# Gate projection work moved from the attention filler to the projection phase, with the filler pacing reset

A Trainium2 kernel in Tile, reviewed for correctness before it was run.

## The reference

~~~python
import math
import jax, jax.numpy as jnp
from jax import lax
import numpy as np
D_MODEL = 1024
BATCH = 1
SEQ = 1024
DEPTH = 1
CHUNK = 64
HEAD_DIM = 64
N_HEADS_A = 8
N_HEADS_B = 8
WIDTH_A = N_HEADS_A * HEAD_DIM
WIDTH_B = N_HEADS_B * HEAD_DIM
LEFT_CHUNKS = 8
BAND = (LEFT_CHUNKS + 1) * CHUNK
REL_CLIP = 256
N_REL = 2 * REL_CLIP + 1
SB_BLOCK = 128
D_FF = -(-8 * D_MODEL // (3 * 256)) * 256
IN_COLS = 3 * WIDTH_A + 3 * WIDTH_B + 2 * D_MODEL
DEEPNORM_ALPHA = (2 * DEPTH) ** 0.25
DEEPNORM_BETA = (8 * DEPTH) ** -0.25
LN_EPS = 1e-5
kernel_name = "hybrid_chunk_relbias_stickbreaking_deepnorm"
def layer_norm(x, g, b):
    xf = x.astype(jnp.float32)
    mu = jnp.mean(xf, axis=-1, keepdims=True)
    var = jnp.mean(jnp.square(xf - mu), axis=-1, keepdims=True)
    y = (xf - mu) * lax.rsqrt(var + LN_EPS) * g.astype(jnp.float32) + b.astype(jnp.float32)
    return y.astype(x.dtype)
def chunk_band_attention(q, k, v, rel_bias):
    B, S, H, dh = q.shape
    nc = S // CHUNK
    qc = q.reshape(B, nc, CHUNK, H, dh)
    pad = ((0, 0), (LEFT_CHUNKS * CHUNK, 0), (0, 0), (0, 0))
    kp = jnp.pad(k, pad).reshape(B, nc + LEFT_CHUNKS, CHUNK, H, dh)
    vp = jnp.pad(v, pad).reshape(B, nc + LEFT_CHUNKS, CHUNK, H, dh)
    kb = jnp.concatenate([kp[:, j:j + nc] for j in range(LEFT_CHUNKS + 1)], axis=2)
    vb = jnp.concatenate([vp[:, j:j + nc] for j in range(LEFT_CHUNKS + 1)], axis=2)
    scores = jnp.einsum('bcqhd,bckhd->bhcqk', qc, kb).astype(jnp.float32) / math.sqrt(dh)
    i = jnp.arange(CHUNK)[:, None]
    p = jnp.arange(BAND)[None, :]
    dist = LEFT_CHUNKS * CHUNK + i - p
    idx = jnp.clip(dist, -REL_CLIP, REL_CLIP) + REL_CLIP
    bias = rel_bias.astype(jnp.float32)[:, idx]
    valid = (jnp.arange(nc)[:, None] + jnp.arange(BAND)[None, :] // CHUNK - LEFT_CHUNKS) >= 0
    scores = scores + bias[None, :, None, :, :]
    scores = jnp.where(valid[None, None, :, None, :], scores, -jnp.inf)
    probs = jax.nn.softmax(scores, axis=-1).astype(v.dtype)
    out = jnp.einsum('bhcqk,bckhd->bcqhd', probs, vb)
    return out.reshape(B, S, H * dh)
def stick_breaking_attention(q, k, v):
    B, S, H, dh = q.shape
    nb = S // SB_BLOCK
    scale = 1.0 / math.sqrt(dh)
    qb = q.reshape(B, nb, SB_BLOCK, H, dh).transpose(1, 0, 2, 3, 4)
    key_pos = jnp.arange(S)
    def one_block(args):
        q_blk, blk = args
        z = jnp.einsum('bqhd,bshd->bhqs', q_blk, k).astype(jnp.float32) * scale
        t = blk * SB_BLOCK + jnp.arange(SB_BLOCK)
        causal = (key_pos[None, :] < t[:, None])[None, None]
        log_keep = jnp.where(causal, jax.nn.log_sigmoid(-z), 0.0)
        suffix = lax.cumsum(log_keep, axis=3, reverse=True) - log_keep
        log_w = jnp.where(causal, jax.nn.log_sigmoid(z) + suffix, -jnp.inf)
        w = jnp.exp(log_w).astype(v.dtype)
        return jnp.einsum('bhqs,bshd->bqhd', w, v)
    out = lax.map(one_block, (qb, jnp.arange(nb)))
    return out.transpose(1, 0, 2, 3, 4).reshape(B, S, H * dh)
def setup_inputs(seed: int = 0) -> dict:
    key = jax.random.key(seed)
    ks = jax.random.split(key, 16)
    D = D_MODEL
    x = jax.random.normal(ks[0], (BATCH, SEQ, D), jnp.float32)
    w_in = jax.random.normal(ks[1], (DEPTH, D, IN_COLS), jnp.float32) * D ** -0.5
    col_scale = jnp.concatenate([
        jnp.ones((2 * WIDTH_A,)), jnp.full((WIDTH_A,), DEEPNORM_BETA),
        jnp.ones((2 * WIDTH_B,)), jnp.full((WIDTH_B,), DEEPNORM_BETA),
        jnp.ones((2 * D,))]).astype(jnp.float32)
    w_in = w_in * col_scale
    b_gate = 0.01 * jax.random.normal(ks[2], (DEPTH, 2 * D), jnp.float32)
    rel_bias = 0.1 * jax.random.normal(ks[3], (DEPTH, N_HEADS_A, N_REL), jnp.float32)
    w_proj_a = jax.random.normal(ks[4], (DEPTH, WIDTH_A, D), jnp.float32) * WIDTH_A ** -0.5
    w_proj_b = jax.random.normal(ks[5], (DEPTH, WIDTH_B, D), jnp.float32) * WIDTH_B ** -0.5
    w_out = jax.random.normal(ks[6], (DEPTH, D, D), jnp.float32) * (D ** -0.5 * DEEPNORM_BETA)
    ln1_g = 1.0 + 0.02 * jax.random.normal(ks[7], (DEPTH, D), jnp.float32)
    ln1_b = 0.02 * jax.random.normal(ks[8], (DEPTH, D), jnp.float32)
    w_ffn_in = jax.random.normal(ks[9], (DEPTH, D, 2 * D_FF), jnp.float32) * D ** -0.5
    w_ffn_out = jax.random.normal(ks[10], (DEPTH, D_FF, D), jnp.float32) * (D_FF ** -0.5 * DEEPNORM_BETA)
    ln2_g = 1.0 + 0.02 * jax.random.normal(ks[11], (DEPTH, D), jnp.float32)
    ln2_b = 0.02 * jax.random.normal(ks[12], (DEPTH, D), jnp.float32)
    return {"x": x, "w_in": w_in, "b_gate": b_gate, "rel_bias": rel_bias,
            "w_proj_a": w_proj_a, "w_proj_b": w_proj_b, "w_out": w_out,
            "ln1_g": ln1_g, "ln1_b": ln1_b, "w_ffn_in": w_ffn_in,
            "w_ffn_out": w_ffn_out, "ln2_g": ln2_g, "ln2_b": ln2_b}
def reference(x, w_in, b_gate, rel_bias, w_proj_a, w_proj_b, w_out,
              ln1_g, ln1_b, w_ffn_in, w_ffn_out, ln2_g, ln2_b):
    B, S, D = x.shape
    split_pts = np.cumsum([WIDTH_A, WIDTH_A, WIDTH_A, WIDTH_B, WIDTH_B, WIDTH_B, D]).tolist()
    for l in range(DEPTH):
        h = x @ w_in[l]
        qa, ka, va, qb, kb, vb, ga, gb = jnp.split(h, split_pts, axis=-1)
        heads_a = lambda t: t.reshape(B, S, N_HEADS_A, HEAD_DIM)
        heads_b = lambda t: t.reshape(B, S, N_HEADS_B, HEAD_DIM)
        y_a = chunk_band_attention(heads_a(qa), heads_a(ka), heads_a(va), rel_bias[l]) @ w_proj_a[l]
        y_b = stick_breaking_attention(heads_b(qb), heads_b(kb), heads_b(vb)) @ w_proj_b[l]
        gate_a = jax.nn.sigmoid(ga + b_gate[l, :D])
        gate_b = jax.nn.sigmoid(gb + b_gate[l, D:])
        mix = (gate_a * y_a + gate_b * y_b) @ w_out[l]
        x = layer_norm(DEEPNORM_ALPHA * x + mix, ln1_g[l], ln1_b[l])
        gu = x @ w_ffn_in[l]
        g, u = jnp.split(gu, 2, axis=-1)
        ffn = (jax.nn.silu(g) * u) @ w_ffn_out[l]
        x = layer_norm(DEEPNORM_ALPHA * x + ffn, ln2_g[l], ln2_b[l])
    return x
_drawn_inputs = setup_inputs
def setup_inputs(seed=0):
    import zlib
    import numpy as np
    out = dict(_drawn_inputs(seed))
    spreads = {}
    factors = {'b_gate': 64.0,
     'rel_bias': 8.0,
     'w_proj_a': 3.309,
     'ln1_g': 2.749,
     'ln1_b': 2.86,
     'ln2_g': 7.991,
     'ln2_b': 8.159}
    for name, (base, spread) in spreads.items():
        noise = np.random.default_rng([zlib.crc32(name.encode()), seed]).standard_normal(out[name].shape)
        drawn = base * np.exp(spread * noise) if base else spread * noise
        out[name] = __import__('jax').numpy.asarray(drawn.astype(out[name].dtype))
    for name, factor in factors.items():
        out[name] = (out[name] * factor).astype(out[name].dtype)
    return out
~~~

## The kernel before

This version passed the check below.

~~~python
from contextlib import ExitStack
import numpy as np
import concourse.bacc as _bacc
import concourse.bass as bass
import concourse.tile as tile
from concourse import bass_utils, mybir
from concourse.masks import make_identity
from concourse._compat import with_exitstack
F32 = mybir.dt.float32
F32R = mybir.dt.float32r
AF = mybir.ActivationFunctionType
ALU = mybir.AluOpType
PSUM = bass.MemoryType.PSUM
DRAM = bass.MemoryType.DRAM
P = 128
S = 1024
D = 1024
KT = D // P
DH = 64
N_PAIR = 4
N_REL = 513
D_FF = 2816
NF = D_FF // P
NP2 = NF // 2
ORDER = (5, 1, 3, 6, 2, 7, 4)
ALPHA = 2.0 ** 0.25
EPS = 1e-5
BIG = 1e30
HW = 512
LO, HI = slice(0, HW), slice(HW, 2 * HW)
LAG = 2
LEAD = (5, 6, 6, 7, 8, 8, 9, 10, 10, 11, 12, 13)
FILL = (30.0, 66.0)
SLOTS = dict(bw=9, pt=4, yt=3, qs=2, kh=2, kl=2, v=2, gt=3, kp=4, op=8, xt=16)
BANKS = dict(mm=2, sc=2, tr=3, pv=1)
@with_exitstack
def hybrid_trunk_kernel(ctx: ExitStack, tc, x, xt, w_in, b_gate, rel_bias, w_proj,
                        w_out, ln1_g, ln1_b, w_ffn_in, w_ffn_out, ln2_g, ln2_b, out):
    nc = tc.nc
    cst = ctx.enter_context(tc.tile_pool(name="cst", bufs=1))
    sml = ctx.enter_context(tc.tile_pool(name="sml", bufs=4))
    ps = ctx.enter_context(tc.tile_pool(name="ps", bufs=1, space=PSUM))
    dr = ctx.enter_context(tc.tile_pool(name="dr", bufs=1, space=DRAM))
    pool = ctx.enter_context(tc.tile_pool(name="slots", bufs=1))
    def slot(tag, name, dtype=F32):
        return pool.tile([P, 1024], dtype, tag=tag, name=name, bufs=SLOTS[tag])
    turn_of = {}
    def cycle(tags, name, dtype=F32):
        turn_of[tags] = turn_of.get(tags, -1) + 1
        return slot(tags[turn_of[tags] % len(tags)], name, dtype)
    QKV = ("qs", "kh", "kl", "v")
    def bank(tag, name):
        return ps.tile([P, HW], F32, tag=tag, name=name, bufs=BANKS[tag])
    def dram(name, n):
        return [dr.tile([P, 1024], F32, name=f"{name}{i}") for i in range(n)]
    mm = nc.tensor.matmul
    tr = nc.tensor.transpose
    dma = nc.sync.dma_start
    ident = cst.tile([P, P], F32, name="ident")
    make_identity(nc, ident)
    neghalf = cst.tile([P, 1], F32, name="neghalf")
    nc.gpsimd.memset(neghalf, -0.5)
    bg = cst.tile([P, 16], F32, name="bg")
    q_dr = [dr.tile([2 * P, S], F32, name=f"q_dr{i}") for i in range(8)]
    k_dr = [dr.tile([2 * P, S], F32, name=f"k_dr{i}") for i in range(8)]
    v_dr = dram("v_dr", 16)
    y_dr = dram("y_dr", 8)
    g_dr = dram("g_dr", 16)
    m_dr = dram("m_dr", 8)
    x1_dr = dram("x1_dr", 8)
    left_dr = {(p, i): dr.tile([P, HW], F32, name=f"left_dr{p}_{i}")
               for i in range(NP2) for p in ORDER}
    rel_dr = dr.tile([8, 896], F32, name="rel_dr")
    def split(dst_h, dst_l, src):
        nc.scalar.copy(dst_h, src)
        nc.vector.tensor_tensor(dst_l, src, dst_h.bitcast(F32), ALU.subtract)
    def mm3(acc, pairs):
        n = len(pairs)
        i = 0
        for lh, ll, rh, rl in pairs:
            mm(acc, lh, rh, start=(i == 0), stop=False)
            mm(acc, lh, rl, start=False, stop=False)
            i += 1
            mm(acc, ll, rh, start=False, stop=(i == n))
    last_load = [None]
    def load_then(dst, src):
        last_load[0] = dma(dst, src).ins
    def prep_left(W, nm, src, tag="op"):
        L = W["L"] = slot("gt", f"wL{nm}")
        load_then(L, src)
        W["hl"] = split_w(L, f"wl{nm}", tag)
    def split_w(raw, nm, tag):
        h = slot(tag, f"{nm}h", F32R)
        l = slot(tag, f"{nm}l", F32R)
        split(h, l, raw)
        return h, l
    def prep_right(W, nm, src, tag, tag_a=None):
        sub = ALU.subtract
        L = W["L"]
        R = W["R"] = slot("gt", f"wR{nm}")
        load_then(R, src)
        ta = slot("kp", f"ta{nm}")
        tb = slot("kp", f"tb{nm}")
        nc.vector.tensor_tensor(ta[:, LO], R[:, LO], L[:, LO], sub)
        nc.vector.tensor_tensor(tb[:, LO], R[:, HI], ta[:, LO], sub)
        nc.vector.tensor_tensor(tb[:, HI], L[:, HI], tb[:, LO], sub)
        W["hb"] = split_w(tb, f"wb{nm}", tag)
        nc.vector.tensor_tensor(ta[:, HI], R[:, HI], R[:, LO], sub)
        W["ha"] = split_w(ta, f"wa{nm}", tag_a or tag)
    def prep_last(W, nm, tag):
        c = slot(tag, f"wc{nm}", F32R)
        split(c[:, LO], c[:, HI], W["R"][:, HI])
        W["c"] = c
    def product(acc, W, ops, p, first):
        if p == 3:
            wh, wl = W["c"][:, LO], W["c"][:, HI]
        else:
            key, half = {1: ("hl", LO), 2: ("hl", HI), 5: ("ha", LO), 7: ("ha", HI),
                         6: ("hb", LO), 4: ("hb", HI)}[p]
            wh, wl = W[key][0][:, half], W[key][1][:, half]
        for kt in range(4):
            ks = slice(kt * P, (kt + 1) * P)
            rh, rl = ops[p][kt]
            for i, (lw, rx) in enumerate(((wh, rh), (wh, rl), (wl, rh))):
                mm(acc, lw[:, ks], rx, start=(first and kt == i == 0),
                   stop=(kt == 3 and i == 2), skip_group_check=not first)
    def pair_steps(nm, W, ops, c, done, xtag="mm"):
        st = {}
        def begin(key, tag, p):
            st[key] = bank(tag, f"{key}{nm}")
            product(st[key], W, ops, p, True)
        def add(dst, src):
            nc.vector.tensor_tensor(dst, src, dst, ALU.add)
        def p1():
            begin("sx", xtag, 1)
            nc.scalar.copy(c("11"), st["sx"])
        def p2():
            begin("sy", "sc", 2)
            add(c("11"), st["sy"])
            done("11", None)
        def p6():
            product(st["sx"], W, ops, 6, False)
            nc.scalar.copy(c("12"), st["sx"])
        def p5():
            begin("sz", "sc", 5)
            nc.scalar.copy(c("22"), st["sz"])
        def p7():
            product(st["sx"], W, ops, 7, False)
            add(c("22"), st["sx"])
            done("22", None)
        def p3():
            product(st["sz"], W, ops, 3, False)
            add(c("12"), st["sz"])
            done("12", None)
        def p4():
            product(st["sx"], W, ops, 4, False)
            done("21", st["sx"])
        return [p1, p2, p6, p5, p7, p3, p4]
    work = []
    for br in range(2):
        for i in range(4):
            work.append(("qk", br * 4 + i, br * 12 + i, br * 12 + 4 + i))
            if i % 2:
                work.append(("v", br * 4 + i - 1, br * 12 + 8 + i - 1, br * 12 + 8 + i))
    N_GATE = 2
    work += [("g", j, 24 + j, 32 + j) for j in range(N_GATE)]
    Wa = [dict() for _ in work]
    def left(i):
        prep_left(Wa[i], f"p{i}", w_in[work[i][2]])
    def right(i):
        prep_right(Wa[i], f"p{i}", w_in[work[i][3]], "op")
        prep_last(Wa[i], f"p{i}", "kp")
    sops = {}
    s_tags = iter(["bw"] * 9 + ["pt"] * 4 + ["yt"] * 3)
    for kt in range(4):
        for nm in ("s24", "s13"):
            sops[nm, kt] = tuple(slot(next(s_tags), f"{nm}{p}{kt}", F32R) for p in "hl")
    order_k = [0, 4, 1, 5, 2, 6, 3, 7]
    xraw = [None] * KT
    for k in order_k:
        xraw[k] = cycle(QKV, f"xraw{k}")
    left(0)
    for k in order_k:
        dma(xraw[k][:, LO], xt[k * P:(k + 1) * P, LO])
    xh = [slot("xt", f"xh{k}", F32R) for k in range(KT)]
    xl = [slot("xt", f"xl{k}", F32R) for k in range(KT)]
    for k in order_k:
        split(xh[k][:, LO], xl[k][:, LO], xraw[k][:, LO])
    R0 = slot("gt", "wRp0")
    dma(R0, w_in[work[0][3]])
    Wa[0]["hr"] = split_w(R0, "wrp0", "op")
    for k in order_k[:2]:
        dma(xraw[k][:, HI], xt[k * P:(k + 1) * P, HI])
    left(1)
    for k in order_k[2:]:
        dma(xraw[k][:, HI], xt[k * P:(k + 1) * P, HI])
    for k in order_k:
        split(xh[k][:, HI], xl[k][:, HI], xraw[k][:, HI])
    for kt in range(4):
        a, b = xraw[kt], xraw[kt + 4]
        s13 = slot("kp", f"s13_{kt}")
        s24 = slot("kp", f"s24_{kt}")
        nc.vector.tensor_tensor(s13[:, LO], a[:, HI], b[:, HI], ALU.add)
        nc.vector.tensor_tensor(s24[:, LO], s13[:, LO], a[:, LO], ALU.subtract)
        nc.vector.tensor_tensor(s24[:, HI], b[:, LO], s24[:, LO], ALU.subtract)
        nc.vector.tensor_tensor(s13[:, HI], a[:, LO], a[:, HI], ALU.subtract)
        for src, nm in ((s24, "s24"), (s13, "s13")):
            split(*sops[nm, kt], src)
    def s_op(nm, half):
        return [tuple(t[:, half] for t in sops[nm, kt]) for kt in range(4)]
    ops_x = {1: [(xh[k][:, LO], xl[k][:, LO]) for k in range(4)],
             2: [(xh[k][:, LO], xl[k][:, LO]) for k in range(4, 8)],
             4: [(xh[k][:, HI], xl[k][:, HI]) for k in range(4, 8)],
             5: s_op("s13", LO), 7: s_op("s13", HI), 6: s_op("s24", LO), 3: s_op("s24", HI)}
    def small_inputs():
        rel_sb = cycle(QKV, "rel_sb")[0:8, 0:896]
        rel_in = cycle(QKV, "rel_in")[0:8, 0:N_REL]
        dma(rel_in, rel_bias)
        nc.vector.tensor_copy(rel_sb[:, 383:896], rel_in[:, ::-1])
        nc.vector.tensor_copy(rel_sb[:, 0:383], rel_in[:, 512:513].to_broadcast([8, 383]))
        dma(rel_dr, rel_sb)
        dma(bg, b_gate)
    def store_hl(d, hi, lo):
        for h in range(2):
            rows = slice(h * DH, (h + 1) * DH)
            dma(d[h * P:h * P + DH], hi[rows].bitcast(F32))
            dma(d[h * P + DH:(h + 1) * P], lo[rows])
    def project_plain(i):
        W, pair = Wa[i], work[i][1]
        accs = {}
        for half in (LO, HI):
            for side, key in enumerate(("hl", "hr")):
                tag = "pv" if side and half == HI else "tr"
                acc = accs[side, half.start] = bank(tag, f"plain{side}_{half.start}")
                wh, wl = W[key]
                mm3(acc, [(wh[:, k * P:(k + 1) * P], wl[:, k * P:(k + 1) * P],
                           xh[k][:, half], xl[k][:, half]) for k in (0, 4, 1, 5, 2, 6, 3, 7)])
        def take():
            for side, (scale, d) in enumerate(((-0.125, q_dr), (1.0, k_dr))):
                h = cycle(QKV, f"hi{side}_{i}", F32R)
                t = cycle(QKV, f"lo{side}_{i}")
                for half in (LO, HI):
                    acc = accs[side, half.start]
                    nc.scalar.activation(h[:, half], acc, AF.Copy, scale=scale)
                    nc.vector.scalar_tensor_tensor(t[:, half], acc, scale,
                                                   h[:, half].bitcast(F32),
                                                   ALU.mult, ALU.subtract)
                store_hl(d[pair], h, t)
        return take
    def project(i):
        kind, pair = work[i][:2]
        tl = {}
        def tile_of(side):
            if side not in tl:
                tl[side] = cycle(QKV, f"c{side}_{i}")
            return tl[side]
        def c(name):
            return tile_of(name[1])[:, (LO, HI)[int(name[0]) - 1]]
        def out_qk(side):
            scale = (-0.125 if pair < 4 else 0.125) if side == "1" else 1.0
            t = tl[side]
            h = cycle(QKV, f"hi{side}_{i}", F32R)
            nc.scalar.activation(h, t, AF.Copy, scale=scale)
            nc.vector.scalar_tensor_tensor(t, t, scale, h.bitcast(F32), ALU.mult, ALU.subtract)
            d = (q_dr, k_dr)[side == "2"]
            store_hl(d[pair], h, t)
        def out_v(side):
            pr = pair + int(side) - 1
            vs = [cycle(QKV, f"v{pr}_{h}", F32R).rearrange("p (t c) -> p t c", t=8)
                  for h in range(2)]
            for hf in range(2):
                tp = bank("tr", f"vtp{pr}_{hf}")
                for j in range(4):
                    o = hf * HW + j * P
                    tr(tp[:, j * P:(j + 1) * P], tl[side][:, o:o + P], ident)
                t3 = tp.rearrange("p (t c) -> p t c", t=4)
                ts_ = slice(4 * hf, 4 * hf + 4)
                for h in range(2):
                    split(vs[h][:, ts_, 0:DH], vs[h][:, ts_, DH:P],
                          t3[:, :, h * DH:(h + 1) * DH])
            for h in range(2):
                dma(v_dr[2 * pr + h].rearrange("p (t c) -> p t c", t=8), vs[h].bitcast(F32))
        def out_g(side):
            dma(g_dr[2 * pair + int(side) - 1], tl[side])
        out = dict(qk=out_qk, v=out_v, g=out_g)[kind]
        def done(name, acc):
            if name == "21":
                nc.scalar.copy(c("21"), acc)
                out("1")
            elif name == "12":
                out("2")
        return pair_steps(f"p{i}", Wa[i], ops_x, c, done)
    def run_pairs(steps, left, right, also=lambda i: None, first=2):
        n = len(steps)
        for j in range(first):
            steps[j][0]()
            steps[j][1]()
        for i in range(n):
            rest = steps[i][2:] if i < first else steps[i]
            for j, p in enumerate(rest):
                p()
                if j == 0 and i + 1 < n:
                    right(i + 1)
                if j == 1 and i + 2 < n:
                    left(i + 2)
            also(i)
    def load_w(srcs, name, raw, hl, lo_eng):
        r = raw(f"wr_{name}")
        hi = hl(f"wh_{name}", F32R)
        lo = hl(f"wl_{name}", F32R)
        srcs = srcs if isinstance(srcs, list) else [(slice(0, 1024), srcs)]
        for cs, src in srcs:
            dma(r[:, cs], src)
        nc.scalar.copy(hi, r)
        lo_eng.tensor_tensor(lo, r, hi.bitcast(F32), ALU.subtract)
        return hi, lo
    def of(tag):
        return lambda name, dtype=F32: slot(tag, name, dtype)
    def load_gate(i, lo_eng):
        return load_w(w_in[24 + (i % 2) * 8 + i // 2], f"g{i}", of("op"), of("op"), lo_eng)
    def gate(i, w):
        gt = slot("gt", f"gate{i}")
        for hf, cs in enumerate((LO, HI)):
            acc = bank("mm", f"gps{i}_{hf}")
            for k in range(KT):
                ks = slice(k * P, (k + 1) * P)
                for j, (lw, rx) in enumerate(((w[0], xh), (w[0], xl), (w[1], xh))):
                    mm(acc, lw[:, ks], rx[k][:, cs], start=(k == j == 0),
                       stop=(k == KT - 1 and j == 2))
                    yield 1.0
            nc.scalar.copy(gt[:, cs], acc)
        dma(g_dr[i], gt)
    left(2)
    take = project_plain(0)
    right(1)
    take()
    run_pairs([project(i) for i in range(1, len(work))], lambda i: left(i + 1) if i > 1 else None,
              lambda i: right(i + 1), lambda i: small_inputs() if i == 2 else None)
    first_gate = 2 * N_GATE
    first_w = load_gate(first_gate, nc.vector)
    def load_qk(hd):
        i, h = hd["i"], hd["h"]
        n = 2 * i + h
        q, k = (d[i][h * P:(h + 1) * P] for d in (q_dr, k_dr))
        for key, part in (("qs", None), ("kh", 0), ("kl", DH)):
            t = hd[key] = slot(key, f"{key}{n}", F32R)
            if part is None:
                dma(t.bitcast(F32), q)
            else:
                for half in (slice(0, DH), slice(DH, P)):
                    dma(t[half].bitcast(F32), k[part:part + DH])
        if hd["br"] == 0:
            hd["bias"] = rel_bias_tile(hd["n"])
    def load_v(hd):
        n = 2 * hd["i"] + hd["h"]
        t = slot("v", f"v{n}", F32R)
        dma(t.bitcast(F32), v_dr[n])
        hd["v"] = t.rearrange("p (t c) -> p t c", t=8)
    def scores(name, hd, b, c0, n):
        q = hd["qs"][:, b * P:(b + 1) * P]
        ksl = slice(b * P + c0, b * P + c0 + n)
        sc = bank("sc", name)
        mm(sc[:, 0:n], q, hd["kh"][:, ksl], start=True, stop=False)
        mm(sc[:, 0:n], q, hd["kl"][:, ksl], start=False, stop=True)
        return sc
    def weight_tiles(nm, g):
        if g == 0:
            return [slot("bw", f"w_{nm}_{i}") for i in range(4)]
        t = [slot("bw", f"w_{nm}_{i}") for i in range(2)]
        return [t[0][:, 0:512], t[0][:, 512:896], t[1][:, 0:256], t[1][:, 256:384]]
    def rel_bias_tile(head):
        braw = slot("kp", f"braw{head}")
        src = rel_dr[head:head + 1, 0:640]
        dma(braw[:, 0:640],
            bass.AP(tensor=src.tensor, offset=src.offset, ap=[[1, P], [1, 640]]))
        bias = slot("kp", f"bias{head}")
        nc.scalar.activation(bias[:, 0:640], braw[:, 0:640][:, ::-1], AF.Copy, scale=-1.0)
        nc.gpsimd.memset(bias[0:DH, 576:640], BIG)
        nc.gpsimd.memset(bias[DH:P, 0:DH], BIG)
        return bias
    def soft_block(hd, b, s):
        nm = f"a{hd['n']}_{b}"
        bias = hd["bias"]
        w = min(5, 8 - b) * P
        st = sml.tile([P, 4], F32, name=f"st_{nm}", tag="st", bufs=8)
        cuts = [(0, 320), (320, 320)] if w == 640 else [(0, w)]
        for i, (c0, n) in enumerate(cuts):
            sc = scores(f"sc_{nm}_{i}", hd, b, c0, n)
            nc.vector.tensor_tensor_reduce(
                out=s[:, c0:c0 + n], in0=sc[:, 0:n], in1=bias[:, c0:c0 + n],
                op0=ALU.add, op1=ALU.min, scale=1.0,
                scalar=(3.0e38 if i == 0 else st[:, 0:1]), accum_out=st[:, i:i + 1])
        m = len(cuts) - 1
        nc.scalar.activation(s[:, 0:w], s[:, 0:w], AF.Exp, bias=st[:, m:m + 1],
                             scale=-1.0, accum_out=st[:, 2:3])
        nc.vector.reciprocal(st[:, 3:4], st[:, 2:3])
        nc.gpsimd.tensor_scalar(s[:, 0:w], s[:, 0:w], st[:, 3:4], 0.0, ALU.mult, ALU.add)
    aside = []
    def ident_ps():
        if not aside:
            aside.append(bank("tr", "ident_ps"))
            nc.vector.memset(aside[0], 0.0)
            nc.vector.tensor_copy(aside[0][:, 0:P], ident)
        return aside[0]
    def stick_block(hd, b, be):
        nm = f"b{hd['n']}_{b}"
        w = (8 - b) * P
        kp = slot("kp", f"kp_{nm}")
        nc.gpsimd.memset(be[:, 0:1], 0.0)
        c1 = max((4 - b) * P, 320)
        cuts = [(0, c1), (c1, w - c1)] if b < 4 else [(0, w)]
        for c0, n in cuts:
            sc = scores(f"sc_{nm}_{c0}", hd, b, c0, n)
            e = c0 + n
            m0 = max(c0, 1)
            nc.scalar.activation(kp[:, c0:e], sc[:, 0:n], AF.Sigmoid, scale=-1.0)
            nc.scalar.activation(be[:, m0:e], sc[:, m0 - c0:n], AF.Sigmoid)
            nc.vector.tensor_tensor_scan(kp[:, c0:e], kp[:, c0:e], ident_ps()[:, 0:n],
                                         kp[:, c0 - 1:c0] if c0 else 0.0,
                                         ALU.mult, ALU.bypass if c0 else ALU.add)
            nc.gpsimd.tensor_tensor(be[:, m0:e], be[:, m0:e], kp[:, m0 - 1:e - 1], ALU.mult)
    def value_steps(hd, g, wt):
        br, h = hd["br"], hd["h"]
        reach = (4, 8)[br]
        q0 = 4 * g
        nm = f"{'ab'[br]}{hd['n']}_{g}"
        pv = []
        kbs = [4, 5, 6, 7, 3, 2, 1, 0] if g == 0 else [7, 6, 5, 4]
        steps = []
        for i, kb in enumerate(kbs):
            lo_q = max(q0, kb - reach)
            hi_q = min(q0 + 3, kb)
            n = (hi_q - lo_q + 1) * P
            pts = []
            def turn(kb=kb, lo_q=lo_q, hi_q=hi_q, n=n, pts=pts):
                tp = bank("tr", f"tp_{nm}_{kb}")
                for qb in range(lo_q, hi_q + 1):
                    tr(tp[:, (qb - lo_q) * P:(qb - lo_q + 1) * P],
                       wt[qb - q0][:, (kb - qb) * P:(kb - qb + 1) * P], ident)
                pt = slot("pt", f"pt_{nm}_{kb}", F32R)
                split(pt[:, 0:n], pt[:, HW:HW + n], tp[:, 0:n])
                pts.append(pt)
            def mult(i=i, kb=kb, lo_q=lo_q, n=n, pts=pts):
                v = hd["v"]
                if i == 0:
                    pv.append(bank("pv", f"pv_{nm}"))
                last = i == len(kbs) - 1
                cs = slice((lo_q - q0) * P, (lo_q - q0) * P + n)
                pt = pts[0]
                mm(pv[0][:, cs], v[:, kb, :], pt[:, 0:n], start=(i == 0), stop=False)
                mm(pv[0][:, cs], v[:, kb, :], pt[:, HW:HW + n], start=False, stop=last)
                if last:
                    yt = hd["yt"]()
                    r = slice(h * DH, (h + 1) * DH)
                    gs = slice(g * HW, (g + 1) * HW)
                    if h == 1 and "yv" not in hd:
                        hd["yv"] = slot("yt", f"yv_{nm}")
                    both = hd.get("yv", yt)
                    nc.scalar.copy(both[:, gs], pv[0])
                    if hd["i"] == 7:
                        nc.vector.tensor_tensor(yt[r, gs], both[0:DH, gs], both[DH:P, gs], ALU.add)
                    elif g == 1:
                        nc.vector.tensor_tensor(yt[r], both[0:DH], both[DH:P], ALU.add)
                    if h == 1 and g == 1 and hd["i"] < 7:
                        dma(y_dr[hd["i"]], yt)
            steps.append((turn, mult, i == 0))
        return steps
    def fill_all():
        w = first_w
        for i in range(first_gate, 16):
            nxt = load_gate(i + 1, nc.gpsimd) if i < 15 else load_proj(0, 0, "op", nc.gpsimd)
            for n, unit in enumerate(gate(i, w)):
                if i == 15:
                    if n in (6, 12, 18, 26):
                        load_y((6, 12, 18, 26).index(n))
                    if n in (28, 34, 40, 46):
                        split_y((28, 34, 40, 46).index(n), nc.gpsimd)
                yield unit
            w = nxt
        for cc in range(4):
            nxt = load_proj(0, cc + 1, "op", nc.gpsimd) if cc < 3 else None
            if cc < 3:
                load_y(4 + cc)
                split_y(4 + cc, nc.gpsimd)
            for j in range(2):
                c = 2 * cc + j
                t = slot("gt", f"gA{c}")
                reload_gate(t, c, 0)
                for hf, cs in enumerate((LO, HI)):
                    acc = bank("mm", f"yAps{c}_{hf}")
                    for k in range(4):
                        ks = slice(j * HW + k * P, j * HW + (k + 1) * P)
                        for n, (lw, rx) in enumerate(((w[0], yh), (w[0], yl), (w[1], yh))):
                            mm(acc, lw[:, ks], rx[k][:, cs], start=(k == n == 0),
                               stop=(k == 3 and n == 2))
                            yield 1.0
                    nc.vector.tensor_tensor(t[:, cs], acc, t[:, cs], ALU.mult)
                if c < KEEP:
                    dma(m_dr[c], t)
                else:
                    kept[c] = t
            w = nxt
    def load_proj(br, cc, raw, eng):
        return load_w([(cs, w_proj[2 * cc + j][:, br * HW:(br + 1) * HW])
                       for j, cs in enumerate((LO, HI))], f"y{br}_{cc}", of(raw), of("op"), eng)
    KEEP, kept = 5, {}
    yh, yl = [None] * 8, [None] * 8
    yraw = {}
    def load_y(i):
        yraw[i] = slot("op", f"yraw{i}")
        dma(yraw[i], y_dr[i])
    def split_y(i, eng):
        raw = yraw.pop(i)
        yh[i] = slot("xt", f"yh{i}", F32R)
        yl[i] = slot("xt", f"yl{i}", F32R)
        nc.scalar.copy(yh[i], raw)
        eng.tensor_tensor(yl[i], raw, yh[i].bitcast(F32), ALU.subtract)
    def reload_gate(t, c, br):
        dma(t, g_dr[2 * c + br])
        col = br * 8 + c
        nc.scalar.activation(t, t, AF.Sigmoid, bias=bg[:, col:col + 1])
    fill = fill_all()
    state = dict(t=0.0, done=False)
    def fill_until(t):
        while state["t"] < t and not state["done"]:
            try:
                state["t"] += next(fill)
            except StopIteration:
                state["done"] = True
    heads = []
    last_yt = []
    for i in range(8):
        ytile = []
        def yt_of(i=i, ytile=ytile):
            if not ytile:
                ytile.append(slot("yt", f"yt{i}"))
                last_yt[:] = ytile
            return ytile[0]
        for h in range(2):
            heads.append(dict(br=i // 4, h=h, n=(i % 4) * 2 + h, yt=yt_of, i=i))
    wunits, vsteps = [], []
    for hd in heads:
        for g in range(2):
            box = []
            for j in range(4):
                def unit(hd=hd, g=g, j=j, box=box):
                    if j == 0:
                        box.extend(weight_tiles(f"{'ab'[hd['br']]}{hd['n']}_{g}", g))
                    (soft_block, stick_block)[hd["br"]](hd, 4 * g + j, box[j])
                wunits.append(unit)
            for st in range(8 - 4 * g):
                vsteps.append((hd, g, st, box))
    wi = 0
    pend = []
    steps_of = {}
    nhead = 12
    goal = 0.0
    load_qk(heads[0])
    load_v(heads[0])
    for si, (hd, g, st, box) in enumerate(vsteps):
        hidx, pos = si // nhead, si % nhead
        if hidx < 15 and pos == 1:
            load_qk(heads[hidx + 1])
        if hidx < 15 and pos == 4:
            load_v(heads[hidx + 1])
        while wi < min(hidx * 8 + LEAD[pos], len(wunits)):
            wunits[wi]()
            wi += 1
        if st == 0:
            steps_of[(hidx, g)] = value_steps(hd, g, box)
        turn, mult, begins = steps_of[(hidx, g)][st]
        turn()
        last = goal
        goal += FILL[hd["br"]] / nhead
        fill_until(0.5 * (last + goal))
        pend.append((mult, begins))
        if len(pend) > LAG:
            m_, begins = pend.pop(0)
            if begins:
                fill_until(goal)
            m_()
        fill_until(goal)
    for m_, _ in pend:
        m_()
    yh[7], yl[7] = slot("xt", "yh7", F32R), slot("xt", "yl7", F32R)
    split(yh[7], yl[7], last_yt[0])
    fill_until(1e9)
    mh, ml = [], []
    for c in range(8):
        m_slot = of("bw") if c < 4 else lambda name, dtype: cycle(QKV, name, dtype)
        mh.append(m_slot(f"mh{c}", F32R))
        ml.append(m_slot(f"ml{c}", F32R))
    acc_t = [slot(tag, f"acc{tt}") for tt, tag in enumerate(["pt"] * 4 + ["yt"] * 3 + ["bw"])]
    for n, c in enumerate((6, 7, 5, 4, 0, 1, 2, 3)):
        if n % 2 == 0:
            w = load_proj(1, c // 2, "op", nc.vector)
        gB = slot("kp", f"gB{c}")
        reload_gate(gB, c, 1)
        if c in kept:
            mA = kept[c]
        else:
            mA = slot("op", f"mA{c}")
            dma(mA, m_dr[c])
        for hf, cs in enumerate((LO, HI)):
            acc = bank("sc", f"yBps{c}_{hf}")
            mm3(acc, [(w[0][:, ks], w[1][:, ks], yh[4 + k][:, cs], yl[4 + k][:, cs])
                      for k, ks in ((k, slice((c % 2) * HW + k * P, (c % 2) * HW + (k + 1) * P))
                                    for k in range(4))])
            nc.vector.tensor_tensor(gB[:, cs], acc, gB[:, cs], ALU.mult)
            nc.vector.tensor_tensor(mA[:, cs], gB[:, cs], mA[:, cs], ALU.add)
            split(mh[c][:, cs], ml[c][:, cs], mA[:, cs])
    def bcast(src, t):
        dma(t, bass.AP(tensor=src.tensor, offset=src.offset, ap=[[0, P], [1, D]]))
        return t
    def layer_norm(t, g, b, name, quick, done=lambda cs: None):
        st = sml.tile([P, 12], F32, name=f"bn_{name}", tag="bn")
        mv = sml.tile([P, 3], F32, name=f"mv_{name}", tag="mv")
        for hf in range(2):
            nc.vector.bn_stats(st[:, 6 * hf:6 * hf + 6], t[:, hf * HW:(hf + 1) * HW])
        nc.vector.bn_aggr(mv[:, 0:2], st)
        nc.vector.tensor_scalar(mv[:, 2:3], mv[:, 1:2], EPS, None, ALU.add)
        nc.gpsimd.tensor_tensor(mv[:, 2:3], mv[:, 2:3], neghalf, ALU.pow)
        nc.vector.scalar_tensor_tensor(t, t, mv[:, 0:1], g, ALU.subtract, ALU.mult)
        if quick:
            for cs in (LO, HI):
                nc.vector.scalar_tensor_tensor(t[:, cs], t[:, cs], mv[:, 2:3], b[:, cs],
                                               ALU.mult, ALU.add)
                done(cs)
        else:
            nc.scalar.activation(t, t, AF.Copy, scale=mv[:, 2:3])
            nc.gpsimd.tensor_tensor(t, t, b, ALU.add)
            done(slice(0, D))
    ops_1 = {p: [] for p in range(1, 8)}
    x1raw = []
    def x1_operands(hf, acc_t):
        for kt in range(4):
            tps = []
            for k in (kt, kt + 4):
                tp = bank("tr", f"x1ps{hf}_{k}")
                for j in range(4):
                    tr(tp[:, j * P:(j + 1) * P], acc_t[4 * hf + j][:, k * P:(k + 1) * P], ident)
                tps.append(tp)
            if hf == 0:
                raw = slot("op", f"x1raw{kt}")
                for i in range(2):
                    o = slot("xt", f"x1A1{i}_{kt}", F32R)
                    split(o[:, LO], o[:, HI], tps[i])
                    nc.scalar.copy(raw[:, (LO, HI)[i]], tps[i])
                    ops_1[1 + i].append((o[:, LO], o[:, HI]))
                x1raw.append(raw)
            else:
                raw = x1raw[kt]
                s13 = slot("kp", f"x1s13_{kt}")
                s24 = slot("kp", f"x1s24_{kt}")
                nc.scalar.copy(s13[:, LO], tps[1])
                nc.vector.tensor_tensor(s13[:, HI], raw[:, LO], tps[0], ALU.subtract)
                nc.vector.tensor_tensor(s13[:, LO], tps[0], s13[:, LO], ALU.add)
                o = slot("bw", f"x1A22_{kt}", F32R)
                split(o[:, LO], o[:, HI], tps[1])
                ops_1[4].append((o[:, LO], o[:, HI]))
                nc.vector.tensor_tensor(s24[:, LO], s13[:, LO], raw[:, LO], ALU.subtract)
                nc.vector.tensor_tensor(s24[:, HI], raw[:, HI], s24[:, LO], ALU.subtract)
                for src, pa, pb, tags in ((s24, 6, 3, ("xt",)), (s13, 5, 7, QKV)):
                    h = cycle(tags, f"x1S{pa}{pb}h_{kt}", F32R)
                    l = cycle(tags, f"x1S{pa}{pb}l_{kt}", F32R)
                    split(h, l, src)
                    ops_1[pa].append((h[:, LO], l[:, LO]))
                    ops_1[pb].append((h[:, HI], l[:, HI]))
    for tt in range(8):
        dma(acc_t[tt], x[tt * P:(tt + 1) * P, :])
    g1 = bcast(ln1_g, slot("kp", "ln1g"))
    b1 = bcast(ln1_b, slot("kp", "ln1b"))
    Wf = [dict() for _ in range(NF)]
    def left_f(f):
        prep_left(Wf[f], f"f{f}", w_ffn_in[f], "pt" if f == 2 else "op")
    def right_f(f):
        prep_right(Wf[f], f"f{f}", w_ffn_in[NF + f], ("bw", "pt")[f % 2],
                   "op" if f == 1 else None)
        if f:
            prep_last(Wf[f], f"f{f}", "op")
    h_of = {}
    def left_sums(i):
        ha, hb = h_of.pop(2 * i), h_of.pop(2 * i + 1)
        sa, sb = slot("op", f"sa{i}"), slot("op", f"sb{i}")
        add = nc.gpsimd.tensor_tensor
        if i < NP2 - 1:
            add(sb[:, LO], ha[:, LO], ha[:, HI], ALU.subtract)
            add(sa[:, LO], ha[:, HI], hb[:, HI], ALU.add)
        else:
            add(sa[:, LO], ha[:, HI], hb[:, HI], ALU.add)
            add(sb[:, LO], ha[:, LO], ha[:, HI], ALU.subtract)
        add(sa[:, HI], sa[:, LO], ha[:, LO], ALU.subtract)
        add(sb[:, HI], hb[:, LO], sa[:, HI], ALU.subtract)
        for p, t in ((5, sa[:, LO]), (1, ha[:, LO]), (2, hb[:, LO]), (4, hb[:, HI]),
                     (6, sa[:, HI]), (7, sb[:, LO]), (3, sb[:, HI])):
            if i < NP2 - 1:
                dma(left_dr[p, i], t)
            else:
                stores.append((left_dr[p, i], t))
    stores = []
    def store_left(n=99):
        with tc.issue_after(last_load[0]):
            for _ in range(min(n, len(stores))):
                dma(*stores.pop(0))
    def up_steps(f):
        tl = {}
        def c(name):
            if name == "12":
                if "h" not in tl:
                    tl["h"] = slot("bw" if f % 2 == 0 and f > 2 else "yt", f"h{f}")
                    h_of[f] = tl["h"]
                return tl["h"][:, LO]
            if "t" not in tl:
                tl["t"] = slot("bw" if f == 2 else "yt", f"gt{f}")
            return tl["t"][:, LO if name == "11" else HI]
        def done(name, acc):
            if name == "11":
                nc.scalar.activation(c("11"), c("11"), AF.Silu)
            elif name == "12":
                nc.vector.tensor_tensor(c("12"), c("12"), c("11"), ALU.mult)
            elif name == "21":
                h = tl["h"]
                nc.scalar.activation(h[:, HI], acc, AF.Silu)
                nc.vector.tensor_tensor(h[:, HI], h[:, HI], c("22"), ALU.mult)
                if f % 2:
                    left_sums(f // 2)
        return pair_steps(f"f{f}", Wf[f], ops_1, c, done, "pv" if f == 2 else "mm")
    for half_k in range(2):
        wo = [load_w(w_out[(4 * half_k + j) * P:(4 * half_k + j + 1) * P, :], f"o{half_k}_{j}",
                     of("gt"), of("xt"), nc.vector) for j in range(4)]
        if half_k == 1:
            left_f(0)
            right_f(0)
            left_f(1)
        for tt in range(8):
            ts_ = slice(tt * P, (tt + 1) * P)
            for hf, cs in enumerate((LO, HI)):
                acc = bank("mm" if hf == 0 else "sc", f"ops{half_k}_{tt}_{hf}")
                mm3(acc, [(mh[4 * half_k + j][:, ts_], ml[4 * half_k + j][:, ts_],
                           wo[j][0][:, cs], wo[j][1][:, cs]) for j in range(4)])
                nc.vector.scalar_tensor_tensor(
                    acc_t[tt][:, cs], acc_t[tt][:, cs], ALPHA if half_k == 0 else 1.0, acc,
                    ALU.mult, ALU.add)
            if half_k == 1:
                layer_norm(acc_t[tt], g1, b1, f"1_{tt}", tt % 4 >= 2)
                dma(x1_dr[tt], acc_t[tt])
                if tt % 4 == 3:
                    x1_operands(tt // 4, acc_t)
                if tt == 3:
                    left_f(2)
    prep_last(Wf[0], "f0", "op")
    run_pairs([up_steps(f) for f in range(NF)], lambda f: left_f(f) if f > 2 else None, right_f,
              first=3)
    acc_t = [None] * 8
    rows = [[None] * NP2, [None] * NP2]
    row_tags = iter([("xt",)] * 16 + [("bw",)] * 6)
    steps = [(p, i) for p in ORDER for i in range(NP2)]
    base = {p: n * NP2 for n, p in enumerate(ORDER)}
    raw_l, t1, ops = {}, {}, {}
    def load_rows(side, i):
        rows[side][i] = cycle(next(row_tags), f"rows{side}_{i}")
        load_then(rows[side][i], w_ffn_out[(2 * i + side) * P:(2 * i + side + 1) * P, :])
    def load(s):
        p, i = steps[s]
        if p in (5, 3):
            load_rows((5, 3).index(p), i)
        if i % 2 == 0:
            raw_l["t"] = slot("gt", f"raw{p}_{i}")
        raw_l[p, i] = raw_l["t"][:, (LO, HI)[i % 2]]
        load_then(raw_l[p, i], left_dr[p, i])
    def right_sums(s):
        p, i = steps[s]
        tt = nc.vector.tensor_tensor
        a, b = rows[0][i], rows[1][i]
        if p == 5:
            t1[i] = slot("kp", f"t1_{i}")[:, LO]
            tt(t1[i], a[:, HI], a[:, LO], ALU.subtract)
        elif p == 3:
            tt(a[:, HI], b[:, HI], a[:, HI], ALU.subtract)
            tt(a[:, LO], a[:, HI], a[:, LO], ALU.add)
    def last_sum(i):
        a, b = rows[0][i], rows[1][i]
        nc.vector.tensor_tensor(b[:, LO], b[:, LO], a[:, LO], ALU.subtract)
    wide = iter(["pt"] * 4 + ["bw"] * 3 + ["kp"] * 4)
    def split_to(tags, name, src):
        t = cycle(tags, name, F32R)
        split(t[:, LO], t[:, HI], src)
        return t
    def split_left(s):
        p, i = steps[s]
        ops["l", s] = split_to(QKV, f"dl{p}_{i}", raw_l.pop((p, i)))
    def load_last(i):
        t = slot("gt", f"raw4_{i}")[:, LO]
        load_then(t, left_dr[4, i])
        ops["l", base[4] + i] = split_to((next(wide),), f"dl4_{i}", t)
    def split_right(s):
        p, i = steps[s]
        if p == 5:
            src = t1.pop(i)
        else:
            src = rows[p in (3, 2, 4)][i][:, HI if p in (3, 7) else LO]
        ops["r", s] = split_to(("xt",) if p == 4 else QKV, f"dr{p}_{i}", src)
    def triple(acc, s, mt, last):
        l, r = ops["l", s], ops["r", s]
        fresh = steps[s][0] in (5, 1, 2)
        lh, ll = (l[:, o + mt * P:o + (mt + 1) * P] for o in (0, HW))
        for n, (lw, rx) in enumerate(((lh, r[:, LO]), (lh, r[:, HI]), (ll, r[:, LO]))):
            mm(acc, lw, rx, start=(fresh and steps[s][1] == n == 0), stop=(last and n == 2),
               skip_group_check=not fresh)
    def take(tt, half, bank_, first):
        dst = acc_t[tt][:, half]
        if first:
            nc.vector.scalar_tensor_tensor(dst, dst, ALPHA, bank_, ALU.mult, ALU.add)
        else:
            nc.vector.tensor_tensor(dst, bank_, dst, ALU.add)
    takes = {5: (4, HI, True), 1: (0, LO, True), 3: (0, HI, True), 6: (0, HI, False),
             2: (0, LO, False), 7: (4, HI, False)}
    def end_row(tt):
        layer_norm(acc_t[tt], *norm2, f"2_{tt}", True,
                   lambda cs: dma(out[tt * P:(tt + 1) * P, cs], acc_t[tt][:, cs]))
    LOADS, SPLITS = 9, 3
    queue = {"load": 0, "sums": 0, "l": 0, "r": 0}
    def advance(kind, upto, f):
        while queue[kind] <= min(upto, len(steps) - 1):
            f(queue[kind])
            queue[kind] += 1
    def feed(s):
        for d in range(SPLITS + 1):
            advance("load", min(s + (LOADS if s > 2 else 9 - s), base[4] - 1), load)
            advance("sums", s + d + 1, right_sums)
            advance("l", min(s + d, base[4] - 1), split_left)
            advance("r", min(s + d, base[4] - 1), split_right)
    def set_of(k):
        return [bank(t, f"dn{k}_{mt}") for mt, t in enumerate(
            ("tr", "tr", "tr", "pv") if k % 2 else ("mm", "mm", "sc", "sc"))]
    sets = {}
    left = []
    for s, (p, i) in enumerate(steps[:base[4]]):
        if s in (3, 6):
            store_left({3: 1, 6: 99}[s])
        feed(s)
        if p == 5 and i >= 3:
            tt = (i + 1) % 8
            acc_t[tt] = slot("op", f"x1_{tt}")
            dma(acc_t[tt], x1_dr[tt])
        if i == 0 and p in (5, 1, 2):
            sets[p] = set_of({5: 1, 1: 2, 2: 3}[p])
            if p != 2:
                sets[{5: 3, 1: 6}[p]] = sets[p]
            if p == 1:
                sets[7] = sets[4] = sets[1]
        if left and i >= 1:
            take(*left.pop(0))
        if p == 6:
            load_last(i)
        if p == 2:
            last_sum(i)
        if p == 7:
            split_right(base[4] + i)
            if i == 0:
                norm2 = [bcast(src, slot("yt", f"ln2{n}"))
                         for src, n in ((ln2_g, "g"), (ln2_b, "b"))]
            if i in (6, 9):
                end_row((6, 9).index(i))
        for mt in range(4):
            triple(sets[p][mt], s, mt, i == NP2 - 1)
        if i == NP2 - 1:
            t0, half, first = takes[p]
            left = [(t0 + mt, half, sets[p][mt], first) for mt in range(4)]
    while left:
        take(*left.pop(0))
    for mt in range(4):
        for i in range(NP2):
            triple(sets[4][mt], base[4] + i, mt, i == NP2 - 1)
        if mt < 2:
            end_row(2 + mt)
        take(4 + mt, LO, sets[4][mt], True)
        end_row(4 + mt)
def granules(w):
    k, n = w.shape[0] // P, w.shape[1] // P
    return np.ascontiguousarray(w.reshape(k, P, n, P).transpose(2, 1, 0, 3).reshape(n, P, k * P))
def layout(inputs):
    arr = {n: np.asarray(a)[0] for n, a in inputs.items()}
    x = arr["x"][::-1]
    arrs = dict(
        x=x, xt=x.T, w_in=granules(arr["w_in"]), b_gate=arr["b_gate"].reshape(16, P).T,
        rel_bias=arr["rel_bias"],
        w_proj=granules(np.concatenate([arr["w_proj_a"], arr["w_proj_b"]])),
        w_out=arr["w_out"], ln1_g=arr["ln1_g"], ln1_b=arr["ln1_b"],
        w_ffn_in=granules(arr["w_ffn_in"]), w_ffn_out=arr["w_ffn_out"],
        ln2_g=arr["ln2_g"], ln2_b=arr["ln2_b"])
    return {n: np.ascontiguousarray(a) for n, a in arrs.items()}
def kernel(**inputs):
    arrs = layout(inputs)
    nc = _bacc.Bacc("TRN2", target_bir_lowering=False, num_devices=1,
                     dynamic_dma_scratch_size=1024)
    ap = {n: nc.dram_tensor(f"in_{n}_dram", a.shape, mybir.dt.from_np(a.dtype),
                            kind="ExternalInput").ap() for n, a in arrs.items()}
    o = nc.dram_tensor("out_0_dram", (1, S, D), F32, kind="ExternalOutput").ap()
    with tile.TileContext(nc) as tc:
        hybrid_trunk_kernel(tc, **ap, out=o[0])
    r = bass_utils.run_bass_kernel_spmd(
        nc, [{f"in_{n}_dram": a for n, a in arrs.items()}], core_ids=[0])
    return np.ascontiguousarray(r.results[0]["out_0_dram"][:, ::-1, :])
~~~

## The change

The change raises `N_GATE` from 2 to 5, so ten of the sixteen gate granules go through the cheaper seven-product pair scheme during the projection phase. Only six are left as plain matmuls to fill TensorE gaps during attention. The filler stream shrinks from 768 to 480 matmul units, so `FILL` is lowered to 18 units per branch-A head and 42 per branch-B head. The filler should still run out just as attention ends.

~~~diff
--- before.py
+++ after.py
@@ -29,9 +29,9 @@
 HW = 512
 LO, HI = slice(0, HW), slice(HW, 2 * HW)
 LAG = 2
 LEAD = (5, 6, 6, 7, 8, 8, 9, 10, 10, 11, 12, 13)
-FILL = (30.0, 66.0)
+FILL = (18.0, 42.0)
 SLOTS = dict(bw=9, pt=4, yt=3, qs=2, kh=2, kl=2, v=2, gt=3, kp=4, op=8, xt=16)
 BANKS = dict(mm=2, sc=2, tr=3, pv=1)
 @with_exitstack
 def hybrid_trunk_kernel(ctx: ExitStack, tc, x, xt, w_in, b_gate, rel_bias, w_proj,
@@ -161,9 +161,9 @@
         for i in range(4):
             work.append(("qk", br * 4 + i, br * 12 + i, br * 12 + 4 + i))
             if i % 2:
                 work.append(("v", br * 4 + i - 1, br * 12 + 8 + i - 1, br * 12 + 8 + i))
-    N_GATE = 2
+    N_GATE = 5
     work += [("g", j, 24 + j, 32 + j) for j in range(N_GATE)]
     Wa = [dict() for _ in work]
     def left(i):
         prep_left(Wa[i], f"p{i}", w_in[work[i][2]])
~~~

## The check

The check is the build for the chip, then a run in the instruction-level simulator with its race detector on. The run must end, and the outputs must be finite and agree with the reference within bounds. The ways it can end:

A. it passes
B. a data race: two accesses to the same memory (SBUF, PSUM or DRAM) that nothing orders, a PSUM bank conflict among them
C. a semaphore race: a wait that different increments can meet, or an increment or clear that is not ordered with a wait and can change what the wait sees
D. deadlock or hang: instructions wait on each other for ever, whether the build finds the cycle, the simulator stops, or the run times out
E. NaN or inf turns up in an output or on the way
F. wrong values: finite, but they differ from the reference by more than the check allows
G. a read of memory that was never written or still holds another tile's data, or an access out of bounds
H. the build refuses the kernel: no space, an operand or instruction that the hardware rules do not allow, or a check of the builder such as low-precision accumulation
I. the chip stops the program with an error

## The review, before the run

**Unit budget.** `first_gate` becomes 10. Gates 10..15 give 6·48 = 288 units, and the four `cc` rounds of 48 give 192, for 480 in total. The pacing gives 8·18 + 8·42 = 480, so the totals match. The order of events inside the stream also has to fit, because it calls `load_y`, which reads `y_dr` tiles that attention itself produces.

**Producers of `y_dr`.** `dma(y_dr[hd["i"]], yt)` is emitted in the last `mult` of g = 1, h = 1. That is the last step of head 2i+1, emitted `LAG = 2` steps later, at si = 12·(2i+1) + 13:
- y_dr[3]: si = 97
- y_dr[4]: si = 121
- y_dr[5]: si = 145
- y_dr[6]: si = 169

**Consumers.** The goal rises by 1.5 per step over 96 branch-A steps, reaching 144, then by 3.5 per step.
- Gate 15 starts after 240 units, near si = 123. `load_y(0..3)` therefore follows y_dr[3] at 97. Safe.
- `load_y(4)` comes with unit 289, at si = 137, after 121. Safe.
- `load_y(5)` comes with unit 337, at si = 150, after 145. Safe by five steps.
- `load_y(6)` comes at the start of `cc = 2`, when unit 385 is requested. The goal first exceeds 384 at si = 164: 144 + 3.5·69 = 385.5. The half-step target there is 383.75, so the closing `fill_until(goal)` issues it. The store to y_dr[6] is not emitted until si = 169.

So `dma(yraw[i], y_dr[i])` for i = 6 is emitted five steps before the only write of that tile. At that point head 13 is at position 8 and its second value group is just starting.

Tile derives dependencies from emission order. It sees a read with no earlier writer, and at most makes the later store wait for that read. No read-after-write edge can appear.

With the old numbers the same load came when 240 + 5.5·k first exceeded 672, at k = 79 and si = 174, after 169. The old version was safe by five steps.

**How it shows.** `y_dr[6]` is a DRAM pool tile of its own, and its only write is emitted after the load. The load therefore reads a tile that has no contents yet. If the build lets it through, the bytes are NaN fill. By the code they would go on into `yh[6]`/`yl[6]` and then every `yBps` product. A refusal at build, or a scheduling cycle, is also possible.

**Other places checked.**
- Gate indexing: `("g", j, 24 + j, 32 + j)` stores g_dr[2j] and g_dr[2j+1], so j = 0..4 covers 0..9. The filler covers 10..15 with `24 + (i % 2) * 8 + i // 2`. All sixteen are written once, before `reload_gate`.
- Right-hand weights: w_in[32..36] exist.
- QKV rotation: three more gate pairs take six more turns, shifting the cycle by two. Later users take balanced sets (eight tiles for `mh`/`ml` 4..7, eight for the x1 sums), and each tag has two slots, so the shift is harmless.
- PSUM: the extra pairs reuse the same `mm`/`sc` sequence in `pair_steps`. The filler still uses `mm` only.
- `op` slots: weight loads per gate and the yraw positions within gate 15 are unchanged.
- `xt` slots: `split_y` starts at n = 28 of gate 15, after xh[0]/xl[0] were last read at n = 26, as before.
- `run_pairs`: `left`/`right` bounds use `len(steps)`, and `small_inputs` still fires at i = 2.
- Numerics: three more gate pairs use the seven-product scheme already accepted for q, k, v and earlier gates.
- Semaphores: all are generated by Tile.

The least trusted place is `load_y(4 + cc)` at cc = 2. Nothing ties it to the store it needs except the `FILL` pacing.

A 3%, B 4%, C 1%, D 7%, E 16%, F 4%, G 55%, H 9%, I 1%.

Forecast: G.

## The result

The version produced NaN or inf.

~~~text
NonfiniteError: y_dr6_115 has 131072 nan elements, 100%
~~~

## The repair

A later version passed the same check. Against the failing version:

~~~diff
--- before.py
+++ after.py
@@ -479,9 +479,9 @@
             w = nxt
         for cc in range(4):
             nxt = load_proj(0, cc + 1, "op", nc.gpsimd) if cc < 3 else None
-            if cc < 3:
-                load_y(4 + cc)
-                split_y(4 + cc, nc.gpsimd)
+            if cc:
+                load_y(3 + cc)
+                split_y(3 + cc, nc.gpsimd)
             for j in range(2):
                 c = 2 * cc + j
                 t = slot("gt", f"gA{c}")
~~~

## Why

The fault is one of program order. In `fill_all` the line `load_y(4 + cc)` with cc = 2 emits `dma(yraw[i], y_dr[i])` for i = 6. The only write of that tile is `dma(y_dr[hd["i"]], yt)` in the last `mult` of the second head of pair 6. After the change the read is emitted first.

**Producer.** Each head has 8 + 4 = 12 steps. Pair 6 holds heads 12 and 13, so the last step of head 13 is si = 13·12 + 11 = 167. The queue `pend` runs a `mult` `LAG = 2` steps later, so the store is emitted at si = 169.

**Consumer.** Gates 10 to 15 yield 6·48 = 288 units, and rounds cc = 0 and 1 yield 96 more. The cc = 2 loads therefore run when unit 385 is requested. The goal reaches 8·18 = 144 after the 96 branch-A steps, then rises by 42/12 = 3.5 per step. It passes 384 at the 69th branch-B step, si = 164, with 385.5. That is five steps before the store.

**Why the earlier version passed.** Its cc = 2 loads came with unit 673. The goal was 240 + 5.5·79 = 674.5 at si = 174, five steps after the store. In both versions the load stands 96 units before the end of the filler. At 5.5 units per step that is about 17 of the 192 steps, and at 3.5 it is about 27. The store stands 23 steps before the end. The slower pace in `FILL` stretched the same tail across the store. Raising `N_GATE` is what shortened the stream and called for the new pace.

**The message.** The tile is [128, 1024], which is 131072 elements. The tool reports that many NaN elements, 100%, in `y_dr6_115`. That fits a tile read before anything was written, in a simulator that fills unwritten memory with NaN. Tile orders accesses by the code order it traced, so a read with no earlier writer gets no edge from the later store.

**The repair.** `if cc:` with `load_y(3 + cc)` and `split_y(3 + cc, nc.gpsimd)` moves each of these loads one round later:
- y_dr[4] at cc = 1: unit 337, si = 150, store at 121.
- y_dr[5] at cc = 2: unit 385, si = 164, store at 145.
- y_dr[6] at cc = 3: unit 433. The half-step target at the 83rd branch-B step is 432.75, so the load comes at si = 178, store at 169.

Every read now follows its write in program order, so Tile can make the dependency. That cures the fault at this pace; it does not silence the check. All the changed lines do this one job. `FILL` and `N_GATE` stay as they were. Nothing in the code yet puts the load after the store in program order except the unit counts.

**Not settled.** The output does not say which instruction the tool was examining. It also does not show whether the later store was made to wait for that read.

## On a chip

By the code it would do harm: the load of `y_dr[6]` has no earlier writer to wait for, so it would bring whatever that DRAM held into `yh[6]`/`yl[6]` and every `yBps` product, stale and possibly finite, and nothing in the code would report it. The Trainium skill's page "DMA: Bandwidth & Descriptors" says that only waiting on the first DMA's completion orders a dependent DMA, and here no such wait can exist. No chip run is shown.

## The review in hindsight

The review found the cause. It counted the store at si = 169 and the load at si = 164, and saw "a read with no earlier writer". It then forecast G, while the result is E.

Its own line "If the build lets it through, the bytes are NaN fill" describes the outcome, yet E got 16% and G 55%. The review reasoned that the load "reads a tile that has no contents yet" and put most weight on G, which names a read of memory never written. It named the NaN fill but did not follow it to the kind of report: this simulator fills unwritten memory with NaN. `y_dr` comes from the `dr` pool, in DRAM, where each tile is given its own name. Nothing had written its bytes when the load read them as float32, so a report of nonfinite data was the likelier form.

The deciding step was to count the pacing per consumer instead of stopping at the matching total of 480. Each `load_y` was compared with its store, and only the one for pair 6 came out on the wrong side.

## What to carry to other kernels

When background work is interleaved by a pace, a matching total does not show that each item lands after what it needs. For every load in the stream, count the step at which it is emitted and the step of the store it depends on, and repeat the count whenever the pace or the amount of work changes. A framework that derives dependencies from program order cannot repair a read emitted before its only write. When the stream still ends at the same step, a slower pace spreads a fixed tail of work over more steps, which moves its loads earlier relative to the producers.
